# Within-chunk combine of the S5 states: PSUM temporaries, chained op order, and relocation of the scan's transition table

A Trainium2 kernel in Tile, reviewed for correctness before it was run.

## The reference

~~~python
import math
import jax, jax.numpy as jnp
from jax import lax
import numpy as np
D_MODEL = 1024
BATCH = 1
SEQ = 1024
DEPTH = 1
GRID_W = 64
CTX_LEN = 256
N_MIXERS = 2
S5_GROUP = 16
S5_GROUPS = D_MODEL // S5_GROUP
S5_STATE = 64
POOL_WINDOWS = (2, 4, 8, 16)
POOL_GROUPS = len(POOL_WINDOWS)
POOL_CH = D_MODEL // POOL_GROUPS
D_FF = 4 * D_MODEL
N_S5 = (DEPTH + N_MIXERS - 1) // N_MIXERS
N_POOL = DEPTH // N_MIXERS
DT_MIN = 1e-3
DT_MAX = 1e-1
EPS = 1e-6
kernel_name = "hybrid_s5_pool_prefix_dit"
def _rmsnorm(x, g):
    xf = x.astype(jnp.float32)
    y = xf * lax.rsqrt(jnp.mean(xf * xf, axis=-1, keepdims=True) + EPS)
    return (y * g.astype(jnp.float32)).astype(x.dtype)
def _modulate(h, shift, scale):
    return h * (1 + scale) + shift
def _mlp(h, w1, b1, w2, b2):
    a = jax.nn.relu(h @ w1 + b1)
    return (a * a) @ w2 + b2
def _s5_discretize(a_re, a_im, log_dt, b_re, b_im):
    f = jnp.float32
    a_re, a_im, b_re, b_im = a_re.astype(f), a_im.astype(f), b_re.astype(f), b_im.astype(f)
    dt = jnp.exp(log_dt.astype(f))[:, None]
    da_re, da_im = a_re * dt, a_im * dt
    mag = jnp.exp(da_re)
    lb_re, lb_im = mag * jnp.cos(da_im), mag * jnp.sin(da_im)
    den = a_re * a_re + a_im * a_im
    num_re, num_im = lb_re - 1.0, lb_im
    k_re = (num_re * a_re + num_im * a_im) / den
    k_im = (num_im * a_re - num_re * a_im) / den
    bb_re = k_re[..., None] * b_re - k_im[..., None] * b_im
    bb_im = k_re[..., None] * b_im + k_im[..., None] * b_re
    return lb_re, lb_im, da_re, da_im, bb_re, bb_im
def _apply_b(ug, bb_re, bb_im):
    return (jnp.einsum('blgh,gph->blgp', ug, bb_re),
            jnp.einsum('blgh,gph->blgp', ug, bb_im))
def _diag_scan(bu_re, bu_im, da_re, da_im, reverse):
    def combine(a, b):
        n1, r1, i1 = a
        n2, r2, i2 = b
        mag = jnp.exp(n2 * da_re)
        ang = n2 * da_im
        p_re, p_im = mag * jnp.cos(ang), mag * jnp.sin(ang)
        return (n1 + n2, p_re * r1 - p_im * i1 + r2, p_re * i1 + p_im * r1 + i2)
    n = jnp.ones((1, bu_re.shape[1], 1, 1), jnp.float32)
    _, h_re, h_im = lax.associative_scan(combine, (n, bu_re, bu_im), reverse=reverse, axis=1)
    return h_re, h_im
def _readout(h_re, h_im, c_re, c_im):
    f = jnp.float32
    return (jnp.einsum('blgp,ghp->blgh', h_re, c_re.astype(f))
            - jnp.einsum('blgp,ghp->blgh', h_im, c_im.astype(f)))
def _s5_mixer(u, uc, a_re, a_im, log_dt, b_re, b_im, c_re, c_im, d_skip, glu_w, glu_b, ctx_out):
    f = jnp.float32
    bsz, n_lat, _ = u.shape
    n_ctx = uc.shape[1]
    ug = u.astype(f).reshape(bsz, n_lat, S5_GROUPS, S5_GROUP)
    ucg = uc.astype(f).reshape(bsz, n_ctx, S5_GROUPS, S5_GROUP)
    y = jnp.zeros_like(ug)
    yc = jnp.zeros_like(ucg) if ctx_out else None
    for d in range(2):
        rev = d == 1
        lb_re, lb_im, da_re, da_im, bb_re, bb_im = _s5_discretize(
            a_re[d], a_im[d], log_dt[d], b_re[d], b_im[d])
        cu_re, cu_im = _apply_b(ucg, bb_re, bb_im)
        hc_re, hc_im = _diag_scan(cu_re, cu_im, da_re, da_im, rev)
        end = 0 if rev else -1
        h0_re, h0_im = hc_re[:, end], hc_im[:, end]
        if ctx_out:
            yc = yc + _readout(hc_re, hc_im, c_re[d], c_im[d])
        lu_re, lu_im = _apply_b(ug, bb_re, bb_im)
        start = -1 if rev else 0
        lu_re = lu_re.at[:, start].add(lb_re * h0_re - lb_im * h0_im)
        lu_im = lu_im.at[:, start].add(lb_re * h0_im + lb_im * h0_re)
        h_re, h_im = _diag_scan(lu_re, lu_im, da_re, da_im, rev)
        y = y + _readout(h_re, h_im, c_re[d], c_im[d])
    def post(yy, uu):
        out = yy.reshape(uu.shape) + d_skip.astype(f) * uu.astype(f)
        z = jax.nn.gelu(out).astype(uu.dtype)
        return z * jax.nn.sigmoid(z @ glu_w + glu_b)
    return post(y, u), (post(yc, uc) if ctx_out else None)
def _window_bounds(n, w):
    t = jnp.arange(n)
    return jnp.maximum(t - w // 2, 0), jnp.minimum(t + w - w // 2, n)
def _pool_grid(xg, w, rows):
    b, n, ch = xg.shape
    g = xg.reshape(b, rows, GRID_W, ch)
    s = jnp.cumsum(jnp.cumsum(g, axis=1), axis=2)
    s = jnp.pad(s, ((0, 0), (1, 0), (1, 0), (0, 0)))
    r_lo, r_hi = _window_bounds(rows, w)
    c_lo, c_hi = _window_bounds(GRID_W, w)
    s_hi = jnp.take(s, r_hi, axis=1)
    s_lo = jnp.take(s, r_lo, axis=1)
    tot = (jnp.take(s_hi, c_hi, axis=2) - jnp.take(s_hi, c_lo, axis=2)
           - jnp.take(s_lo, c_hi, axis=2) + jnp.take(s_lo, c_lo, axis=2))
    cnt = ((r_hi - r_lo)[:, None] * (c_hi - c_lo)[None, :]).astype(jnp.float32)
    return (tot / cnt[None, :, :, None] - g).reshape(b, n, ch)
def _pool_seq(xs, w):
    n = xs.shape[1]
    s = jnp.pad(jnp.cumsum(xs, axis=1), ((0, 0), (1, 0), (0, 0)))
    lo, hi = _window_bounds(n, w)
    cnt = (hi - lo).astype(jnp.float32)[None, :, None]
    return (jnp.take(s, hi, axis=1) - jnp.take(s, lo, axis=1)) / cnt - xs
def _pool_mixer(u, pool_w, pool_scale, rows):
    uf = u.astype(jnp.float32)
    parts = []
    for gi, w in enumerate(POOL_WINDOWS):
        xg = uf[..., gi * POOL_CH:(gi + 1) * POOL_CH]
        parts.append(_pool_grid(xg, w, rows) if rows is not None else _pool_seq(xg, w))
    p = jnp.stack(parts, axis=2).astype(u.dtype)
    y = jnp.einsum('blgc,gcd->blgd', p, pool_w).reshape(u.shape)
    return y * pool_scale
def setup_inputs(seed: int = 0) -> dict:
    key = jax.random.key(seed)
    ks = jax.random.split(key, 32)
    f = jnp.float32
    G, P, H, D = S5_GROUPS, S5_STATE, S5_GROUP, D_MODEL
    def nrm(k, shape, s):
        return jax.random.normal(k, shape, f) * s
    n_idx = jnp.arange(P, dtype=f)
    return {
        "x": nrm(ks[0], (BATCH, SEQ, D), 1.0),
        "c": nrm(ks[1], (BATCH, D), 1.0),
        "ctx": nrm(ks[2], (BATCH, CTX_LEN, D), 1.0),
        "c_ctx": nrm(ks[3], (D,), 1.0),
        "ada_w": nrm(ks[4], (DEPTH, D, 6 * D), 0.5 * D ** -0.5),
        "ada_b": nrm(ks[5], (DEPTH, 6 * D), 0.02),
        "norm1_g": 1.0 + nrm(ks[6], (DEPTH, D), 0.05),
        "norm2_g": 1.0 + nrm(ks[7], (DEPTH, D), 0.05),
        "s5_a_re": -0.5 + nrm(ks[8], (N_S5, 2, G, P), 0.02),
        "s5_a_im": math.pi * n_idx + nrm(ks[9], (N_S5, 2, G, P), 0.02),
        "s5_log_dt": jax.random.uniform(ks[10], (N_S5, 2, G), f,
                                         math.log(DT_MIN), math.log(DT_MAX)),
        "s5_b_re": nrm(ks[11], (N_S5, 2, G, P, H), H ** -0.5),
        "s5_b_im": nrm(ks[12], (N_S5, 2, G, P, H), H ** -0.5),
        "s5_c_re": nrm(ks[13], (N_S5, 2, G, H, P), P ** -0.5),
        "s5_c_im": nrm(ks[14], (N_S5, 2, G, H, P), P ** -0.5),
        "s5_d": nrm(ks[15], (N_S5, D), 1.0),
        "s5_glu_w": nrm(ks[16], (N_S5, D, D), D ** -0.5),
        "s5_glu_b": nrm(ks[17], (N_S5, D), 0.02),
        "pool_w": nrm(ks[18], (N_POOL, POOL_GROUPS, POOL_CH, POOL_CH), POOL_CH ** -0.5),
        "pool_scale": 1.0 + nrm(ks[19], (N_POOL, D), 0.05),
        "mlp_w1": nrm(ks[20], (DEPTH, D, D_FF), D ** -0.5),
        "mlp_b1": nrm(ks[21], (DEPTH, D_FF), 0.02),
        "mlp_w2": nrm(ks[22], (DEPTH, D_FF, D), D_FF ** -0.5),
        "mlp_b2": nrm(ks[23], (DEPTH, D), 0.02),
        "final_g": 1.0 + nrm(ks[24], (D,), 0.05),
    }
def reference(x, c, ctx, c_ctx, ada_w, ada_b, norm1_g, norm2_g,
              s5_a_re, s5_a_im, s5_log_dt, s5_b_re, s5_b_im, s5_c_re, s5_c_im,
              s5_d, s5_glu_w, s5_glu_b, pool_w, pool_scale,
              mlp_w1, mlp_b1, mlp_w2, mlp_b2, final_g):
    n_tok = x.shape[1]
    rows = n_tok // GRID_W
    last_ctx_reader = ((DEPTH - 1) // N_MIXERS) * N_MIXERS
    silu_c = jax.nn.silu(c)
    silu_cc = jax.nn.silu(c_ctx)
    h_ctx = ctx
    for i in range(DEPTH):
        ctx_in = i <= last_ctx_reader
        ctx_out = i < last_ctx_reader
        j = i // N_MIXERS
        mod = silu_c @ ada_w[i] + ada_b[i]
        sh1, sc1, g1, sh2, sc2, g2 = jnp.split(mod[:, None, :], 6, axis=-1)
        xn = _modulate(_rmsnorm(x, norm1_g[i]), sh1, sc1)
        if ctx_in:
            mod_c = silu_cc @ ada_w[i] + ada_b[i]
            csh1, csc1, cg1, csh2, csc2, cg2 = jnp.split(mod_c, 6)
            cn = _modulate(_rmsnorm(h_ctx, norm1_g[i]), csh1, csc1)
        if i % N_MIXERS == 0:
            y, yc = _s5_mixer(xn, cn, s5_a_re[j], s5_a_im[j], s5_log_dt[j],
                              s5_b_re[j], s5_b_im[j], s5_c_re[j], s5_c_im[j],
                              s5_d[j], s5_glu_w[j], s5_glu_b[j], ctx_out)
        else:
            y = _pool_mixer(xn, pool_w[j], pool_scale[j], rows)
            yc = _pool_mixer(cn, pool_w[j], pool_scale[j], None) if ctx_out else None
        x = x + g1 * y
        x = x + g2 * _mlp(_modulate(_rmsnorm(x, norm2_g[i]), sh2, sc2),
                          mlp_w1[i], mlp_b1[i], mlp_w2[i], mlp_b2[i])
        if ctx_out:
            h_ctx = h_ctx + cg1 * yc
            h_ctx = h_ctx + cg2 * _mlp(_modulate(_rmsnorm(h_ctx, norm2_g[i]), csh2, csc2),
                                       mlp_w1[i], mlp_b1[i], mlp_w2[i], mlp_b2[i])
    return _rmsnorm(x, final_g)
_drawn_inputs = setup_inputs
def setup_inputs(seed=0):
    import zlib
    import numpy as np
    out = dict(_drawn_inputs(seed))
    spreads = {}
    factors = {'ctx': 8.0,
     'c_ctx': 8.0,
     'norm1_g': 8.0,
     's5_a_re': 8.0,
     's5_log_dt': 2.743,
     's5_b_re': 3.328,
     's5_b_im': 3.302,
     's5_c_re': 3.281,
     's5_c_im': 3.147,
     's5_glu_b': 8.0,
     'mlp_b1': 6.183,
     'mlp_b2': 8.0}
    for name, (base, spread) in spreads.items():
        noise = np.random.default_rng([zlib.crc32(name.encode()), seed]).standard_normal(out[name].shape)
        drawn = base * np.exp(spread * noise) if base else spread * noise
        out[name] = __import__('jax').numpy.asarray(drawn.astype(out[name].dtype))
    for name, factor in factors.items():
        out[name] = (out[name] * factor).astype(out[name].dtype)
    return out
~~~

## The kernel before

This version passed the check below.

Parts that the change does not touch are left out, as marked.

~~~python
from contextlib import ExitStack
import concourse.bass as bass
import concourse.tile as tile
from concourse import mybir
from concourse._compat import with_exitstack
F32 = mybir.dt.float32
F32R = mybir.dt.float32r
AF = mybir.ActivationFunctionType
OP = mybir.AluOpType
D = 1024
NT = 1024
NC = 256
G = 64
EPS = 1e-6
PI = 3.141592653589793
TWO_PI_1 = 6.28125
TWO_PI_2 = 0.0019350051879882812
TWO_PI_3 = 3.0199159819567796e-07
MAGIC = 12582912.0
NPOW = 11
_W = [("id", 128), ("one", 1), ("hpi", 1), ("cc", 16), ("adab", 48), ("n1g", 8), ("n2g", 8),
      ("fg", 8), ("glub", 8), ("b1", 32), ("b2", 8), ("dg", 64), ("ex", NPOW),
      ("sel", 128), ("are", 64), ("aim", 64), ("ldt", 64)]
CO = {}
# ... lines 25 to 28 left out
NCST = _o
R3 = 776
NR3 = 11776
AHEAD = 2
M8AT = 35
PRE = 27
KSTEP = (1, 6, 12, 20, 31)
POOL_FILL = 2
DVE_E = ((0, 0), (0, 1), (1, 0), (1, 1), (2, 0))
@with_exitstack
def kernel_body(ctx, tc, cst, bc, x, xl, ada_w, glu_w, w1, w2, out):
    nc = tc.nc
    V, S, P, PE, SP = nc.vector, nc.scalar, nc.gpsimd, nc.tensor, nc.sync
    sp = ctx.enter_context(tc.tile_pool(name="sb", bufs=1))
    pp = ctx.enter_context(tc.tile_pool(name="ps", bufs=1, space=bass.MemoryType.PSUM))
    dp = ctx.enter_context(tc.tile_pool(name="dr", bufs=1, space=bass.MemoryType.DRAM))
    ctx.enter_context(tc.manual_schedule())
    T = sp.tile([128, R3 + NR3], F32, name="T")
    UT = sp.tile([128, 2560], F32, name="UT")
    GX = sp.tile([128, 1024], F32, name="GX", tag="gw")
    X0 = sp.tile([128, 3584], F32, name="X0", tag="r0")
    X1 = sp.tile([128, 16896], F32, name="X1", tag="r1")
    E2 = [sp.tile([128, 2048], F32, name=f"E2_{j}", tag=f"r2_{j}") for j in range(8)]
    PS = pp.tile([128, 4096], F32, name="PS")
    DX = dp.tile([8, 128 * 1280], F32, name="DX")
    DY = dp.tile([8, 128 * 1024], F32, name="DY")
    KD = dp.tile([8, 128 * 1024], F32, name="KD")
    def vw(ap, *dims):
        if len(dims) == 1:
            return ap
        names = "abcdef"[:len(dims)]
        return ap.rearrange("p (%s) -> p %s" % (" ".join(names), " ".join(names)),
                            **{names[i]: dims[i] for i in range(len(dims))})
    def size(dims):
        n = 1
        for d in dims:
            n *= d
        return n
    def at(tile_, off, *dims):
        return vw(tile_[:, off:off + size(dims)], *dims)
    def sb(off, *dims):
        assert R3 + off + size(dims) <= R3 + NR3
        return at(T, R3 + off, *dims)
    def bank(i, n=512, o=0):
        return PS[:, 512 * i + o:512 * i + o + n]
    def split(hi, lo, src, eng=V):
        S.copy(hi, src)
        eng.tensor_tensor(lo, src, hi.bitcast(F32), op=OP.subtract)
    def C(name, *dims):
        o, k = CO[name]
        return at(T, o, *(dims or (k,)))
    wo = [NCST]
    def small(*dims):
        o = wo[0]
        wo[0] += size(dims)
        assert wo[0] <= R3, wo[0]
        return at(T, o, *dims)
    ident, one, hpi, adab = C("id"), C("one"), C("hpi"), C("adab")
    BR, BI, S1, S2, S3 = 0, 1024, 2048, 3072, 4096
    PG, PT = 5120, 6656
    ETM = 8192
    SG = 10752
    XU = 6656
# ... lines 92 to 102 left out
    selg = sb(SG, 8, 16, 8)
    P.tensor_copy(selg, vw(ident, 8, 16)[:, :, :, None].to_broadcast([128, 8, 16, 8]))
    sc = small(8, 2)
    ang, dre, kk, tb = (at(E2[i], 0, 64, NPOW) for i in range(4))
    pwr, pwi = at(E2[2], 704, 64, NPOW), at(UT, 576, 64, NPOW)
    KT = 0
    dt, dre1, dim1 = (at(UT, KT + 64 * i, 64) for i in range(3))
    exb = C("ex")[:, None, :].to_broadcast([128, 64, NPOW])
    ssq = bank(1, 160)
    sqt = [at(E2[5], 0, 1280), at(E2[6], 0, 1280), at(E2[7], 0, 1280), at(X0, 2048, 1280)]
# ... lines 113 to 115 left out
    def sum_squares(j):
        a = vw(sqt[sqb[j]], 8, 160)
        for g in range(8):
            PE.matmul(ssq, C("sel"), a[:, g], start=(j, g) == (0, 0), stop=(j, g) == (7, 7))
# ... lines 120 to 122 left out
    V.tensor_tensor(dre1, C("are"), dt, op=OP.mult)
    V.tensor_tensor(ang, dim1[:, :, None].to_broadcast([128, 64, NPOW]), exb, op=OP.mult)
    V.tensor_tensor(dre, dre1[:, :, None].to_broadcast([128, 64, NPOW]), exb, op=OP.mult)
    S.activation(dre, dre, AF.Exp)
    V.tensor_scalar(kk, ang, 1.0 / (2 * PI), MAGIC, op0=OP.mult, op1=OP.add)
    V.tensor_scalar(kk, kk, MAGIC, None, op0=OP.subtract)
    for c in (TWO_PI_1, TWO_PI_2, TWO_PI_3):
        V.scalar_tensor_tensor(ang, kk, -c, ang, op0=OP.mult, op1=OP.add)
# ... lines 131 to 134 left out
    for j in (0, 2):
# ... lines 136 to 138 left out
        sum_squares(j)
    V.tensor_scalar(sc, sc, 1.0, None, op0=OP.add)
    V.reciprocal(sc, sc)
    V.tensor_tensor(sc, sc, C("cc", 8, 2), op=OP.mult)
    are, aim = C("are"), C("aim")
    q = [at(UT, KT + 192 + 64 * i, 64) for i in range(6)]
    V.tensor_tensor(q[1], are, are, op=OP.mult)
    V.tensor_tensor(q[2], aim, aim, op=OP.mult)
    V.tensor_tensor(q[1], q[1], q[2], op=OP.add)
    V.reciprocal(q[1], q[1])
    V.tensor_tensor(pwi, dre, tb, op=OP.mult)
    V.tensor_tensor(pwr, dre, kk, op=OP.mult)
    pt = [sb(PT + 512 * i, 64, 8) for i in range(3)]
    pg = [sb(PG + 512 * i, 64, 8) for i in range(3)]
    fw, bw = slice(0, 64), slice(64, 128)
    for i, pw in ((0, pwr), (1, pwi)):
        S.copy(pt[i][fw], pw[fw, :, 8:0:-1])
        S.copy(pt[i][bw], pw[bw, :, 1:9])
    for j in range(4, 8):
        squares(j)
        sum_squares(j)
    V.tensor_scalar(q[0], pwr[:, :, 1], 1.0, None, op0=OP.subtract)
    V.tensor_tensor(q[3], pwi[:, :, 1], aim, op=OP.mult)
    V.tensor_tensor(q[2], q[0], are, op=OP.mult)
    V.tensor_tensor(q[4], pwi[:, :, 1], are, op=OP.mult)
    V.tensor_tensor(q[2], q[2], q[3], op=OP.add)
    V.tensor_tensor(q[3], q[0], aim, op=OP.mult)
    V.tensor_tensor(q[2], q[2], q[1], op=OP.mult)
    V.tensor_tensor(q[4], q[4], q[3], op=OP.subtract)
    V.tensor_tensor(q[3], q[4], q[1], op=OP.mult)
    for i, pw in ((0, pwr), (1, pwi)):
        S.copy(pg[i][fw], pw[fw, :, 0:8])
        S.copy(pg[i][bw], pw[bw, :, 7::-1])
    br, bi, bd_, bs = (sb(o, 64, 16) for o in (BR, BI, S1, S2))
    def b_bar(a, b):
        gs = slice(a, b)
        n = b - a
        kre, kim = (q[i][:, gs, None].to_broadcast([128, n, 16]) for i in (2, 3))
        t1, t2 = (at(E2[4], 704 * i, n, 16) for i in range(2))
        V.tensor_tensor(t1, br[:, gs], kre, op=OP.mult)
        V.tensor_tensor(t2, bi[:, gs], kim, op=OP.mult)
        V.tensor_tensor(bd_[:, gs], bi[:, gs], kre, op=OP.mult)
        V.tensor_tensor(bi[:, gs], br[:, gs], kim, op=OP.mult)
        V.tensor_tensor(br[:, gs], t1, t2, op=OP.subtract)
        V.tensor_tensor(bi[:, gs], bi[:, gs], bd_[:, gs], op=OP.add)
        V.tensor_tensor(bs[:, gs], br[:, gs], bi[:, gs], op=OP.add)
        V.tensor_tensor(bd_[:, gs], bi[:, gs], br[:, gs], op=OP.subtract)
    b_bar(20, 64)
    V.tensor_tensor(pt[2], pt[0], pt[1], op=OP.add)
    b_bar(0, 20)
    LR = [PS[:, o:o + 64] for o in (2048, 2240)]
    LI = [vw(PS[:, o + 64:o + 192], 64, 2) for o in (2048, 2240)]
    L32 = vw(PS[:, 2560:2816], 2, 32, 2, 2)
    LP = {}
    def pool_transitions():
        o = CO["ldt"][0]
        for n, j, c in ((0, POOL_FILL, at(T, o, 24)), (1, POOL_FILL, at(T, o + 24, 24)), (1, 0, small(24))):
            gs = slice(8 * j, 8 * j + 8)
            lr, li = c[:, 0:8], vw(c[:, 8:24], 8, 2)
            P.tensor_copy(lr, pwr[:, gs, 8 + n])
            P.tensor_scalar(li[:, :, 0], pwi[:, gs, 8 + n], -1.0, None, op0=OP.mult)
            P.tensor_copy(li[:, :, 1], pwi[:, gs, 8 + n])
            LP[n, j] = lr, li
    def transitions():
        for n in range(2):
            li = pwi[:, :, 8 + n]
            V.tensor_copy(LR[n], pwr[:, :, 8 + n])
            V.tensor_scalar(LI[n][:, :, 0], li, -1.0, None, op0=OP.mult)
            V.tensor_copy(LI[n][:, :, 1], li)
        l32 = L32.rearrange("p a g k c -> p (a g) k c")
        V.tensor_copy(l32[:, :, 0], pwr[:, :, 10:11].to_broadcast([128, 64, 2]))
        V.tensor_copy(l32[:, :, 1, 0], pwi[:, :, 10])
        V.tensor_scalar(l32[:, :, 1, 1], pwi[:, :, 10], -1.0, None, op0=OP.mult)
        V.tensor_tensor(pg[2], pg[0], pg[1], op=OP.add)
    nev = [0]
    def e_products(j, hlf):
        eng, tm = (V, at(UT, 0, 5, 512)) if (j, hlf) in DVE_E else (P, sb(ETM, 5, 512))
        er, ei, t = (vw(tm[:, i], 4, 16, 8) for i in (2 * hlf, 2 * hlf + 1, 4))
        gs = slice(8 * j + 4 * hlf, 8 * j + 4 * hlf + 4)
        sh = [128, 4, 16, 8]
        pr, pi, ps_ = (v[:, gs, None].to_broadcast(sh) for v in pt)
        b, d, s = (v[:, gs, :, None].to_broadcast(sh) for v in (br, bd_, bs))
        eng.tensor_tensor(ei, ps_, b, op=OP.mult)
        eng.tensor_tensor(t, pi, s, op=OP.mult)
        eng.tensor_tensor(er, ei, t, op=OP.subtract)
        eng.tensor_tensor(t, pr, d, op=OP.mult)
        eng.tensor_tensor(ei, ei, t, op=OP.add)
        return er, ei
    def e_turn(j, hlf, er, ei):
        for pr_ in range(2):
            b = bank(2 + nev[0] % 2)
            nev[0] += 1
            for gg in range(2):
                g = 2 * pr_ + gg
                for c, e in ((0, er), (1, ei)):
                    PE.transpose(b[:, 128 * (2 * gg + c):128 * (2 * gg + c) + 128],
                                 e[:, g].rearrange("p h t -> p (h t)"), ident)
            S.copy(at(E2[j], 256 * (4 * hlf + 2 * pr_), 512), b)
    def cond1(k):
        for s in range(4):
            PE.matmul(bank(0)[32 * s:32 * s + 2], sc[:, k, :], aw[k][:, 512 * s:512 * s + 512], start=k == 0, stop=k == 7)
    row = at(E2[7], 0, 2048)
    pool_e = {}
    def pool_products(j, hlf):
        pool_e[j, hlf] = e_products(j, hlf)
    R = bank(5, 160, 256)
    v_, r_, t_ = (at(GX, 160 * i, 160) for i in range(3))
# ... lines 246 to 253 left out
    def scale_x(j):
        xv = xu(j, 8, 160)
        V.tensor_tensor(xv, xv, R[:, None].to_broadcast([128, 8, 160]), op=OP.mult)
    tp = {}
    def dve_products(j, hlf):
        tp[j, hlf] = e_products(j, hlf)
    def turn_e(j, hlf):
        e_turn(j, hlf, *(tp if (j, hlf) in DVE_E else pool_e)[j, hlf])
    pool_transitions()
    transitions()
# ... lines 264 to 297 left out
    BD, KS = PT, PT + 768
# ... lines 299 to 304 left out
    def aw2(n):
        if n in C2X:
            return at(GX, 0, 1024)
        if n >= C2C and n % 3 == C2C % 3:
            return at(X0, 2048, 1024)
        return sb(AW2[n % 2 if n < C2C else (n - C2C) % 3 - 1], 1024)
    def load_aw2(n, eng=SP):
        if n < 32:
            part, k = 2 + n // 8, n % 8
            eng.dma_start(out=aw2(n), in_=ada_w[128 * k:128 * k + 128, 1024 * part:1024 * part + 1024])
    def cond2_next():
# ... lines 316 to 320 left out
        for s in range(4):
            PE.matmul(bank(7)[32 * s:32 * s + 1, 0:256], sc[:, k, 0:1], aw2(n)[:, 256 * s:256 * s + 256], start=k == 0, stop=k == 7)
        late.extend([n + 2] if n + 2 <= C2C else [n + 2, n + 3] if n + 2 == C2C + 1 else [n + 3])
        if k < 7:
            return
# ... lines 326 to 329 left out
    def cond2_turn():
        part, rw = turns.pop(0)
        for j in range(8):
            PE.transpose(bank(0)[:, 8 * part + j:8 * part + j + 1], rw[:, 128 * j:128 * j + 128], ident[0:1, 0:1])
    def cond2_mods():
        for part in range(2, 6):
            m = small(8)
            V.tensor_tensor(m, bank(0, 8, 8 * part), adab[:, 8 * part:8 * part + 8], op=OP.add)
            mods.append(m)
    mb = vw(bank(7, 32), 16, 2)
    for j in range(16):
        PE.transpose(mb[:, j], row[0:2, 128 * j:128 * j + 128], ident[0:2, 0:2])
    md = small(16, 2)
    sh1, a1 = md[:, 0:8], md[:, 8:16]
    scale_x(2)
    turn_e(1, 1)
    V.tensor_tensor(md, mb, adab[:, 0:16, None].to_broadcast([128, 16, 2]), op=OP.add)
    V.scalar_tensor_tensor(a1, a1, 1.0, C("n1g")[:, :, None].to_broadcast([128, 8, 2]), op0=OP.add, op1=OP.mult)
    mup = vw(bank(6, 256), 8, 32)
    for g in range(8):
        PE.matmul(mup[:, g], selg[:, g].rearrange("p h t -> p (h t)"), md.rearrange("p a b -> p (a b)"), start=True, stop=True)
    mu = at(T, CO["sel"][0], 8, 2, 8, 2)
    load_aw2(0)
    load_aw2(1)
    S.copy(mu, vw(bank(6, 256), 8, 2, 8, 2))
    turn_e(5, 0)
    pool_products(6, 0)
    scale_x(3)
    dve_products(2, 0)
    def mod_lat(j, g):
        xv = xu(j)[:, g, :, 16:80]
        S.activation(xv, xv, AF.Identity, scale=mu[:, g, 1, j, 0:1], bias=mu[:, g, 0, j, 0:1])
    def mod_ctx(j):
        xv = xu(j)[:, :, :, 0:16]
        sc_, sh_ = (mu[:, :, i, j, 1:2][:, :, :, None].to_broadcast([128, 8, 2, 16]) for i in (1, 0))
        return [lambda: V.tensor_tensor(xv, xv, sc_, op=OP.mult), lambda: V.tensor_tensor(xv, xv, sh_, op=OP.add)]
    def save_u(j):
        SP.dma_start(out=DX[j].rearrange("(p c) -> p c", p=128), in_=xu(j, 1280))
    CT = at(X0, 0, 64, 2, 2, 14)
    LT = at(X1, 0, 64, 2, 2, 66)
    sbk = (0, 1, 6)
    def step(out_, src, n, gs, ta, tb_, eng=V):
        sh = list(out_.shape)
        lr, li = (LR[n][:, gs], LI[n][:, gs]) if eng is V else LP[n, gs.start // 8]
        lr, li = lr[:, :, None, None].to_broadcast(sh), li[:, :, :, None].to_broadcast(sh)
        ops = [lambda: eng.tensor_tensor(ta, src, lr, op=OP.mult),
               lambda: eng.tensor_tensor(tb_, src[:, :, ::-1], li, op=OP.mult),
               lambda: eng.tensor_tensor(out_, out_, ta, op=OP.add),
               lambda: eng.tensor_tensor(out_, out_, tb_, op=OP.add)]
        return ops if eng is V else [ops[i] for i in (0, 2, 1, 3)]
    def woven(*streams):
        streams = [list(q) for q in streams]
        n = max(map(len, streams))
        for i in range(n):
            for q in streams:
                if i < len(q):
                    q[i]()
    ns = [0]
    def states(j, g):
        e, uj = at(E2[j], 0, 8, 2, 128), xu(j)
        b = bank(sbk[ns[0] % 3], 320).rearrange("p (c f s) -> p c f s", c=2, f=2)
        ns[0] += 1
        for c in range(2):
            PE.matmul(b[0:64, c], e[:, g, c, 0:64], uj[:, g], start=True, stop=True)
            PE.matmul(b[64:128, c, :, 16:80], e[:, g, c, 64:128], uj[:, g, ::-1, 16:80][:, :, ::-1], start=True, stop=True)
            PE.matmul(b[64:128, c, :, 0:16], e[:, g, c, 64:128], uj[:, g, ::-1, 0:16][:, :, ::-1], start=True, stop=True)
        S.copy(LT[:, 8 * j + g], b[:, :, ::-1, 14:80])
        S.copy(CT[:, 8 * j + g], b[:, :, ::-1, 0:14])
    def ups(j, a, b):
        n, gs = b - a, slice(8 * j + a, 8 * j + b)
        la, lb = LT[:, gs, :, 1], LT[:, gs, :, 0]
        t = (at(UT, 0, n, 2, 66), at(UT, 1056, n, 2, 66))
        return step(lb, la, 0, gs, *t) + step(lb[:, :, :, 1::2], lb[:, :, :, 0::2], 1, gs, *(v[:, :, :, 0:33] for v in t))
    def ups_ctx(j):
        gs = slice(8 * j, 8 * j + 8)
        ca, cb = CT[:, gs, :, 1], CT[:, gs, :, 0]
        u = (at(UT, 2112, 8, 2, 14), at(UT, 2336, 8, 2, 14))
        return step(cb, ca, 0, gs, *u) + step(cb[:, :, :, 1::2], cb[:, :, :, 0::2], 1, gs, *(v[:, :, :, 0:7] for v in u))
    cr, cd, cs = (sb(o, 64, 16) for o in (S3, S1, S2))
    def gt(j):
        return at(E2[j], 0, 8, 2, 128)
    def start_readout_tables():
        P.tensor_tensor(sb(S2, 1024), sb(S3, 1024), sb(ETM, 1024), op=OP.add)
        P.tensor_tensor(sb(S1, 1024), sb(S3, 1024), sb(ETM, 1024), op=OP.subtract)
        make_g(0)
        P.memset(sb(BD, 768), 0.0)
        make_g(1)
    def make_g(j):
        for hlf in range(2):
            gs = slice(8 * j + 4 * hlf, 8 * j + 4 * hlf + 4)
            gl = slice(4 * hlf, 4 * hlf + 4)
            sh = [128, 4, 16, 8]
            pr, pi, ps_ = (v[:, gs, None].to_broadcast(sh) for v in pg)
            c, d, s = (v[:, gs, :, None].to_broadcast(sh) for v in (cr, cd, cs))
            k1, t = (at(GX, 512 * i, 4, 16, 8) for i in range(2))
            o = [gt(j)[:, gl, i] for i in range(2)]
            k1f, tf = (at(GX, 512 * i, 4, 128) for i in range(2))
            P.tensor_tensor(k1, ps_, c, op=OP.mult)
            P.tensor_tensor(t, pi, s, op=OP.mult)
            P.tensor_tensor(o[0], k1f, tf, op=OP.subtract)
            P.tensor_tensor(t, pr, d, op=OP.mult)
            P.tensor_tensor(o[1], tf, k1f, op=OP.subtract)
    def ksr(j, o, *dims):
        r = 32 + 64 * (j % 2)
        return sb(KS + o, *dims)[r:r + 16]
    def k_blocks(j):
        bd = sb(BD, 8, 2, 48)
        gs = slice(8 * j, 8 * j + 8)
        for c, b_ in ((0, br), (1, bi)):
            S.copy(bd[0:64, :, c, 32:48], b_[0:64, gs])
            S.copy(bd[64:128, :, c, 0:16], b_[64:128, gs])
# ... lines 441 to 446 left out
    def k_evac(j, hlf):
        bv = bank((2, 3)[hlf]).rearrange("p (g h t) -> p g t h", g=4, t=8)
        gh = slice(4 * hlf, 4 * hlf + 4)
        S.copy(ksr(j, 0, 8, 15, 16)[:, gh, 0:8], bv[0:16])
        S.copy(ksr(j, 0, 8, 15, 16)[:, gh, 8:15], bv[32:48, :, 1:8])
        S.copy(ksr(j, 1920, 8, 16)[:, gh], bv[32:48, :, 0])
    def k_finish(j, eng=V):
        k0, kf, dj = ksr(j, 0, 8, 15, 16)[:, :, 7], ksr(j, 1920, 8, 16), ksr(j, 2048, 8, 16)
        eng.tensor_tensor(dj, ident[32:48, None, 32:48].to_broadcast([16, 8, 16]),
                        C("dg")[32:48, 8 * j:8 * j + 8, None].to_broadcast([16, 8, 16]), op=OP.mult)
        eng.tensor_tensor(kf, kf, dj, op=OP.add)
        eng.tensor_tensor(k0, k0, kf, op=OP.add)
# ... lines 459 to 461 left out
    for g in range(8):
        mod_lat(0, g)
    woven(mod_ctx(0))
    save_u(0)
    turn_e(2, 0)
    for j in range(4, 8):
        scale_x(j)
    woven(mod_ctx(1))
    turn = {(0, 2): ((4, 1),), (0, 6): ((6, 0),), (1, 3): ((5, 1),), (1, 7): ((7, 0),), (2, 5): ((6, 1),), (3, 3): ((7, 1),)}
    more = {(4, 1): (5, 1), (6, 0): (7, 0), (5, 1): (6, 1), (6, 1): (7, 1)}
    turned = False
    KAT = (5, 6, 7)
    hooks = {}
    for i, j in enumerate(KAT):
        for g, fs in ((0, [(k_blocks, i)]), (2, [(k_mm, i, 0)]), (3, [(k_evac, i, 0)]), (5, [(k_mm, i, 1)]), (6, [(k_evac, i, 1)])):
            hooks[j, g] = [lambda f=f: f[0](*f[1:]) for f in fs]
    C2AT = [(j, g) for j in range(8) for g in ((3, 7) if j < 3 else (7,) if j == 3 else (1, 4, 6))]
    for j in range(8):
        for g in range(8):
            states(j, g)
            for g_ in [g] if j < 6 else range(2 * g, 2 * g + 2) if j == 6 and g < 4 else []:
                mod_lat(j + 1, g_)
            if j + 1 < 8 and g == (7 if j < 6 else 3):
                save_u(j + 1)
            for f_ in hooks.get((j, g), ()):
                f_()
            while late and (late[0] != 6 or turned):
                load_aw2(late.pop(0), S)
            for e_ in turn.get((j, g), ()):
                turn_e(*e_)
                if e_ in more:
                    pool_products(*more[e_])
                if e_ == (7, 0):
                    SP.dma_start(out=sb(ETM, 1024), in_=bc[:, 3072:4096])
                if e_ == (7, 1):
                    turned = True
                    start_readout_tables()
            if (j, g) in C2AT:
                cond2_next()
        mc = mod_ctx(j + 2) if j + 2 < 8 else []
        if j == 0:
            woven(ups(j, 0, 4), mc)
            woven(ups(j, 4, 8), ups_ctx(j))
        else:
            woven(mc + ups_ctx(j), ups(j, 0, 8))
        if j in KAT:
            k_finish(KAT.index(j))
        if 2 < j < 7:
            make_g(j - 1)
    make_g(6)
    make_g(7)
    m3 = at(UT, 0, 2, 32, 2)
    m12 = [vw(bank(i, 128), 32, 2, 2) for i in (1, 6)]
    def slot(i):
        return CT[:, :, :, 0, i] if i < 14 else LT[:, :, :, 0, i - 14]
    M8, HC, YT, UO = 0, 2048, 6656, (10496, 9216)
    YE, G0R = 2048, 3072
    def load_u(j):
        SP.dma_start(out=sb(UO[j % 2], 1280), in_=DX[j].rearrange("(p c) -> p c", p=128))
    def load_m8(j):
        SP.dma_start(out=at(X0, 1024 * (j % 2), 1024), in_=KD[j].rearrange("(p c) -> p c", p=128))
    def turn_m8(j):
        src = at(X0, 1024 * (j % 2), 8, 8, 16)
        dst = sb(M8 + 1024 * (j % 2), 8, 16, 8)
        if j <= POOL_FILL:
            S.copy(dst, src.rearrange("p g t h -> p g h t"))
        else:
            P.tensor_copy(dst, src.rearrange("p g t h -> p g h t"))
    def load_g0(k):
        SP.dma_start(out=at(X0, G0R, 2, 256), in_=glu_w.rearrange("(k p) n -> p k n", p=128)[:, k:k + 2, 0:256])
    def fill_fours(j, a=0, b=8, q0=0, q1=32, eng=None):
        eng = eng or (P if j == POOL_FILL else V)
        gs, n = slice(8 * j + a, 8 * j + b), q1 - q0
        x_ = LT[:, gs, :, 0]
        t = [at(GX, 0, b - a, 2, n)] * 2 if eng is P else [at(UT, 512 * i, b - a, 2, n) for i in range(2)]
        return step(x_[:, :, :, 2 * q0 + 2:2 * q1 + 1:2], x_[:, :, :, 2 * q0 + 1:2 * q1:2], 1, gs, *t, eng)
    for q in range(1, 40):
        if q - 8 in KSTEP[:-1]:
            k_finish(3 + KSTEP.index(q - 8))
        if q in KSTEP:
            j = 3 + KSTEP.index(q)
            k_blocks(j)
            for hlf in range(2):
                k_mm(j, hlf)
                k_evac(j, hlf)
        if q % 3 == 0:
            cond2_next()
        while late:
            load_aw2(late.pop())
        if turns and q % 3 == 2:
            cond2_turn()
        if q == M8AT:
            turn_m8(0)
            turn_m8(1)
        if q == PRE + 7:
            woven(fill_fours(0, q1=PRE, eng=P))
        if q == 12:
            for i in range(2):
                load_m8(i)
            load_g0(0)
        for hf in range(2):
            p = slot(2 * q - 1)[:, 32 * hf:32 * hf + 32]
            V.tensor_tensor(m12[hf], p[:, :, None].to_broadcast([128, 32, 2, 2]), L32[:, hf], op=OP.mult)
        for hf in range(2):
            V.tensor_tensor(m3[:, hf], m12[hf][:, :, 1, ::-1], slot(2 * q + 1)[:, 32 * hf:32 * hf + 32], op=OP.add)
        for hf in range(2):
            V.tensor_tensor(slot(2 * q + 1)[:, 32 * hf:32 * hf + 32], m12[hf][:, :, 0], m3[:, hf], op=OP.add)
    while turns:
        cond2_turn()
    assert nc2[0] == 32
    zs = []
    warm = small(1)
    def zt(j):
        return vw(zs[j][:, :], 2, 1024)
    def hc_t(j):
        return sb(HC + 2048 * (j % 2), 8, 2, 2, 64)
    def lat(j, f, a=0, b=8):
        return LT[:, 8 * j + a:8 * j + b, :, 1 - f, 2 - f:66 - f]
    def hc_copy(j, f, a=0, b=8):
        hc, s_ = hc_t(j)[:, a:b], lat(j, f, a, b)
        S.copy(hc[0:64, :, :, 1 - f], s_[0:64])
        S.copy(hc[64:128, :, :, f], s_[64:128, :, :, ::-1])
    def fill_pairs(j, a=0, b=8):
        gs = slice(8 * j + a, 8 * j + b)
        t = [at(UT, 1024 * i, b - a, 2, 64) for i in range(2)] if j != POOL_FILL else [at(GX, 0, 8, 2, 64)] * 2
        return step(lat(j, 0, a, b), lat(j, 1, a, b), 0, gs, *t, V if j != POOL_FILL else P)
    def ybank(j, hlf):
        return bank((7, 5, 6)[(2 * j + hlf) % 3])
# ... lines 590 to 596 left out
    def readout(j, hlf):
# ... lines 598 to 608 left out
        ye = at(X0, YE + 512 * hlf, 4, 128)
        S.copy(ye, vw(b, 4, 128))
        SP.dma_start(out=DY[j].rearrange("(g p c) -> p g c", g=8, p=128)[:, 4 * hlf:4 * hlf + 4], in_=ye)
    def load_y(j):
        SP.dma_start(out=sb(YT + 1024 * (j % 2), 1024), in_=DY[j].rearrange("(p c) -> p c", p=128))
    def act(j):
        yt = sb(YT + 1024 * (j % 2), 1024)
        S.activation(yt, yt, AF.Gelu_apprx_tanh)
        zs.append(sp.tile([128, 2048], F32R, name=f"z_{j}", tag=f"r2_{j}"))
        z = zt(j)
        S.copy(z[:, 0], yt)
        (V if j > 4 else P).tensor_tensor(z[:, 1], yt, z[:, 0].bitcast(F32), op=OP.subtract)
    def mm3(o, wt, xt, start, stop):
        PE.matmul(o, wt[0], xt[0], start=start, stop=False)
        PE.matmul(o, wt[0], xt[1], start=False, stop=False)
        PE.matmul(o, wt[1], xt[0], start=False, stop=stop)
    halves = [slice(0, 512), slice(512, 1024)]
    def gate01_w(k):
        raw = at(X0, G0R, 2, 256)[:, k % 2]
# ... lines 628 to 632 left out
    def gate01(k):
        w, z = at(GW0, 512 * (k % 2), 2, 256), zt(k)
        for a, b in ((0, 0), (1, 0), (0, 1)):
            for d in range(2):
                for hf, hs_ in enumerate(halves):
                    PE.matmul(bank(2 * d + hf), w[:, a, 128 * d:128 * d + 128], z[:, b, hs_],
                              start=k == 0 and not a + b, stop=k == 7 and b == 1)
# ... lines 640 to 643 left out
    load_m8(3)
    woven(fill_fours(POOL_FILL))
    woven(fill_pairs(POOL_FILL))
    GW0 = sp.tile([128, 1024], F32R, name="GW0", tag="gw")
    for i in range(AHEAD):
        readout_u(i // 2, i % 2)
    woven(fill_fours(0, q0=PRE))
    for a in (0, 4):
        hc_copy(0, 1, a, a + 4)
        woven(fill_pairs(0, a, a + 4))
        hc_copy(0, 0, a, a + 4)
    cond2_mods()
    g1, sh2, a2, g2 = mods
    g2b2 = small(8)
    V.scalar_tensor_tensor(a2, a2, 1.0, C("n2g"), op0=OP.add, op1=OP.mult)
    V.tensor_tensor(g2b2, g2, C("b2"), op=OP.mult)
    def raw_gw(k):
        return at(UT, 768 * (k % 5), 768) if k % 5 < 3 else at(X0, 768 * (k % 5 - 3), 768)
    def load_gw(k):
        SP.dma_start(out=raw_gw(k), in_=glu_w[128 * k:128 * k + 128, 256:1024])
# ... lines 664 to 666 left out
    for j in range(9):
        if j + 1 < 8:
            if j == 0:
                woven(fill_fours(1, 0, 4))
                hc_copy(1, 1, 0, 4)
                turn_m8(2)
                woven(fill_pairs(1, 0, 4))
            elif j + 1 != POOL_FILL:
                woven(fill_fours(j + 1))
                hc_copy(j + 1, 1)
                woven(fill_pairs(j + 1))
        if j == 7:
            W = sp.tile([128, 16896], F32R, name="W", tag="r1")
# ... lines 680 to 689 left out
        if j == 0:
            S.activation(warm, one, AF.Gelu_apprx_tanh)
        elif j + 1 == POOL_FILL:
            for f in (1, 0):
                hc_copy(j + 1, f, 0, 4)
        elif j + 1 < 8:
            hc_copy(j + 1, 0)
        if j < 8:
            readout(j, 1)
            load_y(j)
        if j == 0:
            hc_copy(1, 0, 0, 4)
            woven(fill_fours(1, 4, 8))
            hc_copy(1, 1, 4, 8)
            woven(fill_pairs(1, 4, 8))
            hc_copy(1, 0, 4, 8)
        if j + 1 == POOL_FILL:
# ... lines 707 to 710 left out
        if j:
            for i in (4, 5) if j == 1 else (j + 4,):
                if i < 8:
                    load_m8(i)
# ... lines 715 to 725 left out
    A = sp.tile([128, 3584], F32R, name="A", tag="r0")
    acc = sb(0, 8, 1024)
    ss = at(UT, 2048, 512)
    ring = [[sb(10240 + 512 * i, 512) for i in range(3)] + [at(UT, 512 * i, 512) for i in range(4)]]
    nt = [0]
    def tmp():
        nt[0] += 1
        return ring[0][nt[0] % len(ring[0])]
    for d in range(8):
        S.dma_start(out=acc[:, d], in_=xl[128 * d:128 * d + 128])
    def gate(b, d, hf, k):
        w, z, ds_ = gw[k], zt(k), slice(128 * d - 256, 128 * d - 128)
        mm3(b, (w[:, 0, ds_], w[:, 1, ds_]), (z[:, 0, halves[hf]], z[:, 1, halves[hf]]), k == 0, k == 7)
    raw = sb(8192, 2048), at(UT, 0, 2048)
    def wpart(i):
        return at(W, 4096 * i, 4096)
    def raw1(b):
        return vw(raw[b > 1], 8, 256)
    def load_w1(b):
        SP.dma_start(out=raw1(b), in_=w1.rearrange("(k p) f -> p k f", p=128)[:, :, 256 * b:256 * b + 256])
    def load_w2(b):
        SP.dma_start(out=vw(raw[0], 2, 1024), in_=w2.rearrange("(k p) f -> p k f", p=128)[:, 2 * b:2 * b + 2])
    def w1s(b):
        return vw(wpart((3, 1)[b % 2]), 2, 8, 256)
    def w2s(b):
        return vw(wpart((0, 2)[b % 2]), 2, 2, 1024)
    def split_w1(b):
        split(w1s(b)[:, 0], w1s(b)[:, 1], raw1(b))
    def split_w2(b, eng=V):
        split(w2s(b)[:, 0], w2s(b)[:, 1], vw(raw[0], 2, 1024), eng)
    zf = {}
    def z_sum(d, hf):
# ... lines 758 to 766 left out
    def sq_sum(toks):
        n, o = toks.stop - toks.start, toks.start % 512
        return ss if n == 512 else sb(8192 + o, n)
    def sum_sq(d, toks, eng=None):
        n, ss = toks.stop - toks.start, sq_sum(toks)
        if d == 0:
            S.activation(ss, acc[:, d, toks], AF.Square)
        else:
            sq = tmp()[:, 0:n]
            S.activation(sq, acc[:, d, toks], AF.Square)
            (eng or P).tensor_tensor(ss, ss, sq, op=OP.add)
    def gate_outs(units, hf, sq=True):
        for i in range(len(units) + 1):
            if i == 0:
                z_sum(units[0][0], hf)
            if i + 1 < len(units):
                z_sum(units[i + 1][0], hf)
            if i < len(units):
                gate_out(bank(units[i][1]), units[i][0], hf)
            if i and sq:
# ... lines 787 to 805 left out
    def norm_rows(r, b, toks=halves[0]):
        n = toks.stop - toks.start
        for c in range(n // 128):
            PE.matmul(bank(b, 128, 128 * c), r[:, c:c + 1].to_broadcast([128, 128]), ident, start=True, stop=True)
        return bank(b, n)
    def norm2(ds, hf, rb, eng=V):
        hs_, xn = halves[hf], {}
        def first(d):
            xn[d] = tmp()
            V.tensor_tensor(xn[d], acc[:, d, hs_], rb, op=OP.mult)
            S.activation(xn[d], xn[d], AF.Identity, scale=a2[:, d:d + 1], bias=sh2[:, d:d + 1])
        for d in ds[:2]:
            first(d)
# ... lines 819 to 830 left out
    for k in range(8):
        if k in (3, 7):
            gate01(k if k == 7 else 6)
        for d in range(2, 6):
            gate(bank(2 + d), d, 0, k)
# ... lines 836 to 865 left out
    def m1_mm(b, f, hf, ks=range(8)):
        o = bank((2, 0, 1, 3)[na[0] % 4])
        w, fs = w1s(b), slice(128 * f, 128 * f + 128)
        for k in ks:
            z = zt(k)
# ... lines 871 to 874 left out
    def m1_out(b, f, o):
        r = tmp()
        a = at(A, 1024 * (na[0] % 4), 2, 512) if na[0] % 4 < 3 else at(GW0, 0, 2, 512)
        na[0] += 1
        S.activation(r, o, AF.Relu, bias=C("b1")[:, 2 * b + f:2 * b + f + 1])
# ... lines 880 to 882 left out
    def m2_(b, toks, ds, aa, o_=0):
        w = w2s(b)
        n = toks.stop - toks.start
        ts = slice(o_, o_ + n)
        for f in range(2):
            for d in ds:
                ds_ = slice(128 * d, 128 * d + 128)
                mm3(bank(4 + d % 4, n), (w[:, 0, f, ds_], w[:, 1, f, ds_]), (aa[f][:, 0, ts], aa[f][:, 1, ts]), f == 0, f == 1)
        for d in ds:
            o = acc[:, d, toks]
            V.scalar_tensor_tensor(o, bank(4 + d % 4, n), g2[:, d:d + 1], o, op0=OP.mult, op1=OP.add)
    def m2_sq(b, toks, ds, aa, o_=0, eng=None):
        for d in ds:
            m2_(b, toks, [d], aa, o_)
# ... lines 897 to 916 left out
    aa = {}
    for i, (b, hf) in enumerate(order[:-1]):
        if i == 1:
            oo = {}
            for n in range(16):
                if n == 3:
                    r_, *_ = norm_cols(7)
                elif n == 9:
                    rb = norm_rows(r_, 2)
                na[0] += n // 8
# ... lines 927 to 943 left out
            next_w2(1)
        else:
            aa[b, hf] = [m1_(b, f, hf) for f in range(2)]
        if b == 2:
# ... lines 948 to 952 left out
        if i == 2:
            next_w1(2)
        elif i == 3:
            next_w2(2)
        elif b > 1 and hf == 0 and b < 15:
            next_w1(b + 1)
            next_w2(b + 1)
    first, toks = halves[0], (slice(512, 768), slice(768, 1024))
    m2_sq(15, first, range(5), aa[15, 0], eng=V)
    ab = [m1_(15, 0, 1)]
# ... lines 963 to 981 left out
    for d in range(8):
        m2_sq(15, toks[1], [d], ab, 256)
        last(d, first, rb)
        if d == 2:
            r_ = next(n1)
        elif d > 2:
            next(n1, 0)
    rb = norm_rows(r_, 3, toks[0])
# ... lines 990 to 1007 left out
def _layout(i):
# ... lines 1009 to 1017 left out
    def par(v):
        return np.asarray(v)[0].transpose(0, 2, 1).reshape(128, G)
    ldt = np.repeat(np.asarray(i["s5_log_dt"])[0][:, None, :], 64, 1).reshape(128, G)
    ex = np.tile(np.array(list(range(9)) + [16, 32], f), (128, 1))
    tok = np.arange(128) % 8
    sel = (tok[:, None] == tok[None]).astype(f)
    dg = np.tile(np.asarray(i["s5_d"])[0].reshape(G, 16).T, (8, 1))
# ... lines 1025 to 1035 left out
_INS = ["cst", "bc", "x", "xl", "ada_w", "glu_w", "w1", "w2"]
def kernel(**inputs):
# ... lines 1038 to 1045 left out
    for name in _INS:
        a = _np.ascontiguousarray(laid[name])
        arrays[f"in_{name}_dram"] = a
        args.append(nc.dram_tensor(f"in_{name}_dram", a.shape, _mybir.dt.from_np(a.dtype), kind="ExternalInput").ap())
    args.append(nc.dram_tensor("out_0_dram", (D, NT), _mybir.dt.float32, kind="ExternalOutput").ap())
# ... lines 1051 to 1056 left out
~~~

## The change

The up-sweep that merges neighbouring chunk states (`ups`, formerly also `ups_ctx`) used SBUF temporaries in UT. It now keeps its two product buffers in PSUM at columns TA and TB, and a new `chained` helper issues each piece's first product between the two adds of the piece before, so dependent VectorE ops are kept apart. To free the space, the states matmuls rotate over two banks instead of three. The power-32 coefficients are parked in an unused half of bank 7, and the expanded table L32 is built by `scan_transitions()` just before the scan.

~~~diff
--- before.py
+++ after.py
@@ -188,8 +188,10 @@
     b_bar(0, 20)
     LR = [PS[:, o:o + 64] for o in (2048, 2240)]
     LI = [vw(PS[:, o + 64:o + 192], 64, 2) for o in (2048, 2240)]
     L32 = vw(PS[:, 2560:2816], 2, 32, 2, 2)
+    TA, TB = 2432, 2960
+    L32R, L32I = PS[:, 3840:3904], PS[:, 3904:3968]
     LP = {}
     def pool_transitions():
         o = CO["ldt"][0]
         for n, j, c in ((0, POOL_FILL, at(T, o, 24)), (1, POOL_FILL, at(T, o + 24, 24)), (1, 0, small(24))):
@@ -204,13 +206,16 @@
             li = pwi[:, :, 8 + n]
             V.tensor_copy(LR[n], pwr[:, :, 8 + n])
             V.tensor_scalar(LI[n][:, :, 0], li, -1.0, None, op0=OP.mult)
             V.tensor_copy(LI[n][:, :, 1], li)
+        V.tensor_copy(L32R, pwr[:, :, 10])
+        V.tensor_copy(L32I, pwi[:, :, 10])
+        V.tensor_tensor(pg[2], pg[0], pg[1], op=OP.add)
+    def scan_transitions():
         l32 = L32.rearrange("p a g k c -> p (a g) k c")
-        V.tensor_copy(l32[:, :, 0], pwr[:, :, 10:11].to_broadcast([128, 64, 2]))
-        V.tensor_copy(l32[:, :, 1, 0], pwi[:, :, 10])
-        V.tensor_scalar(l32[:, :, 1, 1], pwi[:, :, 10], -1.0, None, op0=OP.mult)
-        V.tensor_tensor(pg[2], pg[0], pg[1], op=OP.add)
+        V.tensor_copy(l32[:, :, 0], L32R[:, :, None].to_broadcast([128, 64, 2]))
+        V.tensor_copy(l32[:, :, 1, 0], L32I)
+        V.tensor_scalar(l32[:, :, 1, 1], L32I, -1.0, None, op0=OP.mult)
     nev = [0]
     def e_products(j, hlf):
         eng, tm = (V, at(UT, 0, 5, 512)) if (j, hlf) in DVE_E else (P, sb(ETM, 5, 512))
         er, ei, t = (vw(tm[:, i], 4, 16, 8) for i in (2 * hlf, 2 * hlf + 1, 4))
@@ -366,9 +371,9 @@
     def save_u(j):
         SP.dma_start(out=DX[j].rearrange("(p c) -> p c", p=128), in_=xu(j, 1280))
     CT = at(X0, 0, 64, 2, 2, 14)
     LT = at(X1, 0, 64, 2, 2, 66)
-    sbk = (0, 1, 6)
+    sbk = (0, 1)
     def step(out_, src, n, gs, ta, tb_, eng=V):
         sh = list(out_.shape)
         lr, li = (LR[n][:, gs], LI[n][:, gs]) if eng is V else LP[n, gs.start // 8]
         lr, li = lr[:, :, None, None].to_broadcast(sh), li[:, :, :, None].to_broadcast(sh)
@@ -386,26 +391,37 @@
                     q[i]()
     ns = [0]
     def states(j, g):
         e, uj = at(E2[j], 0, 8, 2, 128), xu(j)
-        b = bank(sbk[ns[0] % 3], 320).rearrange("p (c f s) -> p c f s", c=2, f=2)
+        b = bank(sbk[ns[0] % 2], 320).rearrange("p (c f s) -> p c f s", c=2, f=2)
         ns[0] += 1
         for c in range(2):
             PE.matmul(b[0:64, c], e[:, g, c, 0:64], uj[:, g], start=True, stop=True)
             PE.matmul(b[64:128, c, :, 16:80], e[:, g, c, 64:128], uj[:, g, ::-1, 16:80][:, :, ::-1], start=True, stop=True)
             PE.matmul(b[64:128, c, :, 0:16], e[:, g, c, 64:128], uj[:, g, ::-1, 0:16][:, :, ::-1], start=True, stop=True)
         S.copy(LT[:, 8 * j + g], b[:, :, ::-1, 14:80])
         S.copy(CT[:, 8 * j + g], b[:, :, ::-1, 0:14])
-    def ups(j, a, b):
-        n, gs = b - a, slice(8 * j + a, 8 * j + b)
-        la, lb = LT[:, gs, :, 1], LT[:, gs, :, 0]
-        t = (at(UT, 0, n, 2, 66), at(UT, 1056, n, 2, 66))
-        return step(lb, la, 0, gs, *t) + step(lb[:, :, :, 1::2], lb[:, :, :, 0::2], 1, gs, *(v[:, :, :, 0:33] for v in t))
-    def ups_ctx(j):
+    def ups(j):
+        def piece(out_, src, n, a, b):
+            sh = list(out_.shape)[1:]
+            return step(out_, src, n, slice(8 * j + a, 8 * j + b), *(vw(PS[:, o:o + size(sh)], *sh) for o in (TA, TB)))
         gs = slice(8 * j, 8 * j + 8)
-        ca, cb = CT[:, gs, :, 1], CT[:, gs, :, 0]
-        u = (at(UT, 2112, 8, 2, 14), at(UT, 2336, 8, 2, 14))
-        return step(cb, ca, 0, gs, *u) + step(cb[:, :, :, 1::2], cb[:, :, :, 0::2], 1, gs, *(v[:, :, :, 0:7] for v in u))
+        la, lb, ca, cb = LT[:, gs, :, 1], LT[:, gs, :, 0], CT[:, gs, :, 1], CT[:, gs, :, 0]
+        return [piece(lb[:, 0:4], la[:, 0:4], 0, 0, 4), piece(lb[:, 4:8], la[:, 4:8], 0, 4, 8), piece(cb, ca, 0, 0, 8),
+                piece(lb[:, :, :, 1::2], lb[:, :, :, 0::2], 1, 0, 8), piece(cb[:, :, :, 1::2], cb[:, :, :, 0::2], 1, 0, 8)]
+    def chained(pieces, between=()):
+        between = list(between)
+        pieces[0][0]()
+        for i, (_, m2, a1, a2) in enumerate(pieces):
+            m2()
+            a1()
+            if i + 1 < len(pieces):
+                pieces[i + 1][0]()
+            elif between:
+                between.pop(0)()
+            a2()
+        for f in between:
+            f()
     cr, cd, cs = (sb(o, 64, 16) for o in (S3, S1, S2))
     def gt(j):
         return at(E2[j], 0, 8, 2, 128)
     def start_readout_tables():
@@ -498,13 +514,9 @@
                     start_readout_tables()
             if (j, g) in C2AT:
                 cond2_next()
         mc = mod_ctx(j + 2) if j + 2 < 8 else []
-        if j == 0:
-            woven(ups(j, 0, 4), mc)
-            woven(ups(j, 4, 8), ups_ctx(j))
-        else:
-            woven(mc + ups_ctx(j), ups(j, 0, 8))
+        chained(ups(j), mc)
         if j in KAT:
             k_finish(KAT.index(j))
         if 2 < j < 7:
             make_g(j - 1)
@@ -534,8 +546,9 @@
         gs, n = slice(8 * j + a, 8 * j + b), q1 - q0
         x_ = LT[:, gs, :, 0]
         t = [at(GX, 0, b - a, 2, n)] * 2 if eng is P else [at(UT, 512 * i, b - a, 2, n) for i in range(2)]
         return step(x_[:, :, :, 2 * q0 + 2:2 * q1 + 1:2], x_[:, :, :, 2 * q0 + 1:2 * q1:2], 1, gs, *t, eng)
+    scan_transitions()
     for q in range(1, 40):
         if q - 8 in KSTEP[:-1]:
             k_finish(3 + KSTEP.index(q - 8))
         if q in KSTEP:
~~~

## The check

The check is the build for the chip, then a run in the instruction-level simulator with its race detector on. The run must end, and the outputs must be finite and agree with the reference within bounds. The ways it can end:

A. it passes
B. a data race: two accesses to the same memory (SBUF, PSUM or DRAM) that nothing orders, a PSUM bank conflict among them
C. a semaphore race: a wait that different increments can meet, or an increment or clear that is not ordered with a wait and can change what the wait sees
D. deadlock or hang: instructions wait on each other for ever, whether the build finds the cycle, the simulator stops, or the run times out
E. NaN or inf turns up in an output or on the way
F. wrong values: finite, but they differ from the reference by more than the check allows
G. a read of memory that was never written or still holds another tile's data, or an access out of bounds
H. the build refuses the kernel: no space, an operand or instruction that the hardware rules do not allow, or a check of the builder such as low-precision accumulation
I. the chip stops the program with an error

## The review, before the run

**PSUM map, in fp32 columns.**
- LR and LI fill 2048..2432.
- TA is 2432..2960 and TB is 2960..3488. The largest piece is 4·2·66 = 528, and the strided one is 8·2·33 = 528. The context pieces are 224 and 112. TA therefore ends exactly where TB starts, and LI[1] ends exactly where TA starts.
- L32 (2560..2816) lies under TA, and R (2816..2976) lies under both. L32 is now written by `scan_transitions()` after the last `chained(ups(j), mc)` and is read only in the scan. The visible uses of R are the `scale_x` calls. The last of these, `for j in range(4, 8): scale_x(j)`, precedes the loop and runs on VectorE too.

**Bank 6.** TB covers columns 0..416 of bank 6. The states no longer use it, since `sbk = (0, 1)` and the index is `% 2`. `mup` used bank 6 before the loop. Its `S.copy(mu, ...)` overlaps TB in bytes, so Tile orders it before the first TB write. During the loop, the visible PE and ScalarE code uses banks 0 and 1 (states), 2 and 3 (`e_turn`, k blocks) and 7 (cond2). VectorE therefore has banks 4 to 6 to itself.

**Bank 7, the least trusted place.** L32R and L32I sit at 3840..3968, columns 256..383 of the bank.
- `mb` uses columns 0..31 and cond2 writes `0:256`, so no visible write touches the parked bytes.
- Each cond2 group starts with `start=k == 0`. The Trainium skill's PSUM page says this clears written-bits over the whole bank and leaves data alone. VectorE reads do not depend on the bits.
- The kernel already relied on this: `mup` issues eight `start=True` matmuls into one bank and reads all the columns afterwards.
- C2AT has 6 + 1 + 12 = 19 entries, so at `scan_transitions()` the third cond2 group is open with k = 0..2 done. The VectorE read shares the bank but not the columns, and Tile serialises same-bank accesses within PS. The next cond2 comes at q = 3.
- What remains is a write to the upper half in lines not shown, or a simulator objection to reading beside an open group.

**Order inside `chained`.** The issue order is m1₀ m2₀ a1₀ m1₁ a2₀ m2₁ a1₁ m1₂ a2₁ m2₂ a1₂ m1₃ a2₂ m2₃ a1₃ m1₄ a2₃ m2₄ a1₄ [between] a2₄.
- TA is rewritten only after the a1 that reads it, and TB only after the a2 that reads it.
- m1₃ reads the even slots of `lb` over all eight groups, which are final after a2₀ and a2₁.
- m1₄ reads `cb`, which is final after a2₂.
- Each add order matches the old `step`, so the arithmetic is unchanged.
- `mod_ctx` runs its multiply before a2₄ and its add after. Both still come before the states that use them. An empty list is handled.

**Operand rules.** Products take LT or CT from SBUF and LR or LI from PSUM. Adds take LT or CT from SBUF and one temporary from PSUM. No VectorE op has two PSUM tensor inputs, which the skill's PSUM page forbids. Everything is fp32. Single VectorE accesses cross the bank 4/5 and 5/6 boundaries. The skill's advanced-details page allows reads over several banks, the one-bank limit the PSUM page gives is for matmul outputs, and PS is one contiguous tile. No GpSimd op touches the new PSUM buffers.

**Shapes.** `sh = list(out_.shape)[1:]` gives three dimensions for `vw`. The group slices 0..4, 4..8 and 0..8 match the first dimension of each piece. The coefficient broadcasts are unchanged in form.

**Lifetimes and sync.** `transitions()` still reads pwr and pwi where it did, before E2[2] and UT are reused, and `pg[2]` is still computed there. Removing the UT accesses only removes dependencies. Manual scheduling keeps program order, Tile generates the semaphores, and the change adds no tile and moves no slot's first write or last access, so no new cycle appears. In the scan, `m12` in banks 1 and 6 is ordered after the last states evacuation and the last TB read.

**Uninitialised reads.** TA and TB are always written over exactly the range that is then read. L32 is fully written: plane 0 with two copies, plane 1 with both components.

Chances: A 87, B 2, C 1, D 1, E 1, F 4, G 2, H 2, I 0.
Forecast: A.

## The result

The version passed the check. It also gave the right result on a Trainium2 chip.

## An earlier try

An earlier version of this change produced NaN or inf:

~~~text
NonfiniteError: PS_78 has 9 nonfinite elements, 0.10986328125%
~~~

From that version to this one:

~~~diff
--- before.py
+++ after.py
@@ -184,19 +184,19 @@
         V.tensor_tensor(bs[:, gs], br[:, gs], bi[:, gs], op=OP.add)
         V.tensor_tensor(bd_[:, gs], bi[:, gs], br[:, gs], op=OP.subtract)
     b_bar(20, 64)
     V.tensor_tensor(pt[2], pt[0], pt[1], op=OP.add)
     b_bar(0, 20)
     LR = [PS[:, o:o + 64] for o in (2048, 2240)]
     LI = [vw(PS[:, o + 64:o + 192], 64, 2) for o in (2048, 2240)]
     L32 = vw(PS[:, 2560:2816], 2, 32, 2, 2)
     TA, TB = 2432, 2960
-    L32R, L32I = C("are"), C("aim")
+    L32R, L32I = PS[:, 3840:3904], PS[:, 3904:3968]
     LP = {}
     def pool_transitions():
         o = CO["ldt"][0]
         for n, j, c in ((0, POOL_FILL, at(T, o, 24)), (1, POOL_FILL, at(T, o + 24, 24)), (1, 0, small(24))):
             gs = slice(8 * j, 8 * j + 8)
             lr, li = c[:, 0:8], vw(c[:, 8:24], 8, 2)
             P.tensor_copy(lr, pwr[:, gs, 8 + n])
             P.tensor_scalar(li[:, :, 0], pwi[:, gs, 8 + n], -1.0, None, op0=OP.mult)
             P.tensor_copy(li[:, :, 1], pwi[:, gs, 8 + n])
~~~

## Which parts matter

Each of these was run through the same check:

- the change without its part at lines 370 to 370 (from `sbk = (0, 1, 6)`) of the kernel before: passed the check

## Why

**The parking place decided it.** The earlier try differs in one line: `L32R, L32I = C("are"), C("aim")` instead of PSUM columns 3840..3968. That version gave nonfinite values and this one passes, so the fault lay in where the coefficients waited.

The code shows a cause. `_W` lists `("sel", 128)`, `("are", 64)`, `("aim", 64)` in a row. Later comes `mu = at(T, CO["sel"][0], 8, 2, 8, 2)`, which is 8·2·8·2 = 256 columns. If offsets follow list order (the lines that compute `CO` are left out), `mu` covers exactly sel, are and aim.

In code order, `transitions()` parks the values, `S.copy(mu, ...)` follows, and `scan_transitions()` reads much later. With the parking in are and aim, that read returns modulation numbers. Every access is ordered and every byte was written, so neither a race nor an uninitialised read arises.

**Why it appeared as inf or NaN.** The intended factors decay: `s5_a_re` is about -0.5 times 8, so the power has magnitude below one. Half of `mu` holds `(1 + scale)·norm1_g`, and `norm1_g` is scaled by 8. The scan multiplies by L32 in `range(1, 40)`, which is 39 steps. 8^39 is about 1.7e35, and 10^39 exceeds the fp32 limit of about 3.4e38. Overflow is therefore plausible, though this growth was not measured.

The tool text gives 9 elements at 0.10986328125%, hence 8192 in all. One `m12` write has 128·32·2·2 = 16384 elements, so the count does not match the write. Each add of the scan reads one half of `m12`, 128·32·2 = 8192 elements, which fits, but which instruction first showed the value is not settled.

**Why bank 7 holds.** `mb` takes columns 0..31 and the cond2 matmuls take `0:256`, while the parked values take 256..383. A later `start=True` in the bank clears written-bits and leaves data. At `scan_transitions()` the third cond2 group is open after 19 calls, and the VectorE read beside it was accepted. Had cond2 used a full 512-column bank, it would have overwritten the coefficients on the partitions it writes, 0, 32, 64 and 96 (not run).

**Why the PSUM temporaries hold.** TA spans 2432..2960, TB spans 2960..3488, and the largest piece is 528 columns. L32 at 2560..2816 lies under TA, so it cannot be built until the last `chained(ups(j), mc)` is done. `scan_transitions()` stands after that. Filling L32 in `transitions()`, as before, would have let TA overwrite it (not run).

**Why `chained` keeps the numbers.** The first product of the next piece is emitted after `a1()`, the reader of TA. The next `m2()` comes after `a2()`, the reader of TB. Moving the next first product ahead of `a1()` would replace the product before it is added (not run). The fourth piece reads `lb` after both halves are final, and the fifth reads `cb` after the third.

**The run with a part left out proves little.** It restores `sbk = (0, 1, 6)` but keeps `sbk[ns[0] % 2]`, so index 2 is never reached. The states still use banks 0 and 1, and that version does the same work. Sharing bank 6 between states and TB was not run.

## On a chip

The one chip run gave the right result, so nothing in this version is known to differ there. Whether VectorE traffic in banks 4 to 6 and its read in bank 7 ever meet another engine in the same bank and quadrant is something the check looks for, since it counts a PSUM bank conflict as a data race, and it reported none. That hazard rests on the PSUM page cited in the review, and the freedom of banks 4 to 6 rests on the printed code.

## The review in hindsight

The forecast was right. The step that decided it was the column map: TA ending where TB starts, L32 rebuilt after the last use of TA, and "no visible write touches the parked bytes" for 3840..3968.

The review named bank 7, the parked coefficients, as the place of least trust. The earlier try failed at this same pair of names, with a different storage place. The test the review applied, listing every later writer of those bytes up to the late read, would also have exposed that try: `mu` starts at `CO["sel"][0]` and is 256 columns long.

The emission order written out for `chained` matches the code. Its count of 19 cond2 calls agrees with `assert nc2[0] == 32`, since the scan adds 13 more. The remaining doubt, about lines left out and a read beside an open accumulation group, was closed only by the run. No real flaw shows.

## What to carry to other kernels

When a change moves the reader of a value to a much later point, list every later write into the bytes where the value waits, including views built from a neighbour's offset with a larger size. Here the one-line move from the constants area to unused PSUM columns separated a nonfinite run from a pass. Correct ordering does not protect a value that a legitimate later write replaces. When a run leaves out one line, check that the line can still act: a longer bank list under an unchanged `% 2` tests nothing.
